# A change to a kernel

A Trainium2 kernel in raw Bass. Each change is traced through the code before it is run; then its result is given, and at the end why.

## The inputs

From the reference program:

~~~python
D_MODEL = 1024
BATCH = 1
SEQ = 512
DEPTH = 2
DEC_BATCH = 1
DEC_SEQ = 32
PAST_LEN = 128
CHUNK = 64
N_MIXERS = 2
N_POOL_LAYERS = (DEPTH + 1) // 2
N_ATTN_LAYERS = DEPTH // 2
POOL_WINDOWS = (2, 4, 8, 16)
N_POOL_GROUPS = 4
POOL_GROUP = D_MODEL // N_POOL_GROUPS
POOL_HIST = max(POOL_WINDOWS) - 1
N_HEADS = 16
HEAD_DIM = D_MODEL // N_HEADS
LEFT_CHUNKS = 8
BAND_CHUNKS = LEFT_CHUNKS + 1
REL_MAX = 256
N_REL = CHUNK + REL_MAX
N_GROUPS = 4
EXPERTS_PER_GROUP = 8
N_EXPERTS = N_GROUPS * EXPERTS_PER_GROUP
TOP_K = 2
D_EXPERT = D_MODEL // 2
MOE_BLOCK = 128
EPS = 1e-6
kernel_name = "streaming_pool_bandattn_hmoe"
f32 = jnp.float32
_drawn_inputs = setup_inputs
def setup_inputs(seed: int = 0) -> dict:
    key = jax.random.key(seed)
    ks = jax.random.split(key, 24)
    def nrm(k, shape, scale):
        return scale * jax.random.normal(k, shape, f32)
    kv_keep = min(LEFT_CHUNKS * CHUNK, PAST_LEN)
    return {
        "x_prompt": nrm(ks[0], (BATCH, SEQ, D_MODEL), 1.0),
        "x_sample": nrm(ks[1], (DEC_BATCH, DEC_SEQ, D_MODEL), 1.0),
        "cache_pool": nrm(ks[2], (N_POOL_LAYERS, DEC_BATCH, POOL_HIST, D_MODEL), 1.0),
        "cache_k": nrm(ks[3], (N_ATTN_LAYERS, DEC_BATCH, kv_keep, N_HEADS, HEAD_DIM), 1.0),
        "cache_v": nrm(ks[4], (N_ATTN_LAYERS, DEC_BATCH, kv_keep, N_HEADS, HEAD_DIM), 1.0),
        "norm_mix": 1.0 + nrm(ks[5], (DEPTH, D_MODEL), 0.02),
        "norm_ffn": 1.0 + nrm(ks[6], (DEPTH, D_MODEL), 0.02),
        "pool_w": nrm(ks[7], (N_POOL_LAYERS, N_POOL_GROUPS, POOL_GROUP, POOL_GROUP), POOL_GROUP ** -0.5),
        "pool_scale": 0.3 + nrm(ks[8], (N_POOL_LAYERS, D_MODEL), 0.05),
        "attn_w_qkv": nrm(ks[9], (N_ATTN_LAYERS, D_MODEL, 3 * D_MODEL), D_MODEL ** -0.5),
        "attn_w_o": nrm(ks[10], (N_ATTN_LAYERS, D_MODEL, D_MODEL), D_MODEL ** -0.5),
        "attn_q_gain": 1.0 + nrm(ks[11], (N_ATTN_LAYERS, HEAD_DIM), 0.02),
        "attn_k_gain": 1.0 + nrm(ks[12], (N_ATTN_LAYERS, HEAD_DIM), 0.02),
        "attn_rel_bias": nrm(ks[13], (N_ATTN_LAYERS, N_HEADS, N_REL), 0.1),
        "moe_w_r1": nrm(ks[14], (DEPTH, D_MODEL, N_GROUPS), D_MODEL ** -0.5),
        "moe_b_r1": nrm(ks[15], (DEPTH, N_GROUPS), 0.01),
        "moe_w_r2": nrm(ks[16], (DEPTH, N_GROUPS, D_MODEL, EXPERTS_PER_GROUP), D_MODEL ** -0.5),
        "moe_b_r2": nrm(ks[17], (DEPTH, N_GROUPS, EXPERTS_PER_GROUP), 0.01),
        "moe_w_gate": nrm(ks[18], (DEPTH, N_EXPERTS, D_MODEL, D_EXPERT), D_MODEL ** -0.5),
        "moe_w_up": nrm(ks[19], (DEPTH, N_EXPERTS, D_MODEL, D_EXPERT), D_MODEL ** -0.5),
        "moe_w_down": nrm(ks[20], (DEPTH, N_EXPERTS, D_EXPERT, D_MODEL), D_EXPERT ** -0.5),
    }
def setup_inputs(seed=0):
    import zlib
    import numpy as np
    out = dict(_drawn_inputs(seed))
    spreads = {}
    factors = {'attn_q_gain': 6.623, 'attn_k_gain': 3.13, 'moe_b_r1': 3.589, 'attn_rel_bias': 2.718}
    for name, (base, spread) in spreads.items():
        noise = np.random.default_rng([zlib.crc32(name.encode()), seed]).standard_normal(out[name].shape)
        drawn = base * np.exp(spread * noise) if base else spread * noise
        out[name] = __import__('jax').numpy.asarray(drawn.astype(out[name].dtype))
    for name, factor in factors.items():
        out[name] = (out[name] * factor).astype(out[name].dtype)
    return out
~~~

## The kernel

This version passes the check below. Parts that the changes do not touch are left out, as marked.

~~~python
from contextlib import ExitStack
import numpy as np
import concourse.bass as bass
from concourse import mybir
P = 128
F32 = mybir.dt.float32
F32R = mybir.dt.float32r
I32 = mybir.dt.int32
ALU = mybir.AluOpType
ACT = mybir.ActivationFunctionType
AX = mybir.AxisListType
EPS = 1e-6
POOL_WINDOWS = (2, 4, 8, 16)
HIST = max(POOL_WINDOWS) - 1
HALO = 16
BLK = 64
NEG = -1e30
PAD = 4096.0
# ... lines 19 to 24 stand in the diff
        a = np.asarray(a, np.float32)
        if a.ndim == 1:
            a = np.broadcast_to(a, (P, a.size))
        a = a.reshape(P, -1)
        at = sum(x.shape[1] for x in parts)
        cols[name] = (at, a.shape[1])
        parts.append(a)
    p = np.arange(P)
    put("before", p[:, None] < p[None, :])
    put("ones", np.ones((P, P)))
# ... lines 35 to 40 stand in the diff
        inside = (d >= 0) & (d < w)
        bands += [inside / np.float32(w) - np.eye(P),
                  inside / np.minimum(p + 1, w)[None, :].astype(np.float32) - np.eye(P)]
        put(f"band_halo{g}", ((d + P < w)[:, :HALO]) / np.float32(w))
        with_history = np.zeros((P, SS), np.float32)
# ... lines 46 to 48 left out
    tok = np.arange(NT)[None, :] * P + p[:, None]
# ... lines 50 to 63 left out
def encoder(nc, A, O, cols):
    S, D = A["x_prompt"].shape[1:]
    SS = A["x_sample"].shape[1]
    T = S + SS
    NT = -(-T // P)
    ROWS = [P] * (NT - 1) + [SS]
    assert S == (NT - 1) * P and SS == 32 and T == S + SS
    KT = D // P
    NH, HD = A["cache_k"].shape[3:]
    PAIRS = NH // 2
    KEEP = A["cache_k"].shape[2]
    L, NEXP, _, FE = A["moe_w_gate"].shape
    FT = FE // P
    NG = A["moe_w_r1"].shape[2]
    EPG = A["moe_w_r2"].shape[3]
    NR = NG + NEXP
# ... lines 80 to 82 left out
    PW = D // len(POOL_WINDOWS)
    XROWS = T
    SLOTS = 3
    QUARTERS = 4
    SLOT = KT * 512
    QUART = SLOT // QUARTERS
# ... lines 89 to 92 left out
    with ctx:
        def sb(name, shape, dt=F32):
            return ctx.enter_context(nc.sbuf_tensor(name, shape, dt))
        def sem(name):
            return ctx.enter_context(nc.semaphore(name))
        def per_layer(name):
            return [sem(f"{name}_{l}") for l in range(L)]
# ... lines 100 to 119 left out
        gain = sb("gain", [P, D])
# ... lines 121 to 126 left out
        rstd = sb("rstd", [P, 4, NT])
# ... lines 128 to 133 left out
        gcol_first = [sb(f"gcol_first{u}", [BLK, 1], I32) for u in range(2)]
        gcol = sb("gcol", [P, 1], I32)
        ps = ctx.enter_context(nc.psum_tensor("ps", [P, 8, 512], F32))
        def const(name, rows=P):
            at, n = cols[name]
            return cst[0:rows, at:at + n]
# ... lines 140 to 143 left out
        xg = nat[:, 0:D]
# ... lines 145 to 148 left out
        qk_flat = qk[:, :, :].rearrange("p a n -> p (a n)")
        qT = qk[:, 0, :].rearrange("p (c t) -> p c t", c=PAIRS)
        kT = qk[:, 1, :].rearrange("p (c t) -> p c t", c=PAIRS)
        rows_h = qk_flat[:, 0:NT * D].rearrange("p (i d) -> p i d", i=NT)
        at = NT * D
# ... lines 154 to 158 left out
        silu = nat[0:BLK, 4 * D:4 * D + FE]
# ... lines 160 to 164 left out
        att_gain = qk_flat[:, 2 * KT * T - 2 * D:2 * KT * T - D]
        pool_gain = qk_flat[:, 0:D]
# ... lines 167 to 173 stand in the diff
        FIRST = 2
        taken = {"nat": 2 * D, "qk": route_at}
        def scratch(where, *shape):
            n = int(np.prod(shape))
            flat = nat[:, :] if where == "nat" else qk_flat
# ... lines 179 to 209 left out
        r["S"] = nc.alloc_sbuf_tensor_at("slot_rows", [P, PT, BLK], F32R, offset=nat_at + 4 * D)[:, :, :]
        r["Vi"] = nc.alloc_sbuf_tensor_at("index_rows", [P, 2, NT, NB], F32R, offset=gain_at)[:, :, :, :]
# ... lines 212 to 222 stand in the diff
        IOTA = D - T
        iota = [ffn_gain[:, T:D], gain[:, T:T + T - IOTA]]
        assert P < IOTA < T and T + T - IOTA <= D
        hT_route = third_pair[:, 0, :].rearrange("p (k t) -> p k t", k=KT)
        oT = hT_route
# ... lines 228 to 232 left out
        rw_groups = xT_flat[:, 0:KT * NG]
        rw_experts = xT_flat[:, KT * NG:KT * NR].rearrange("p (g n) -> p g n", g=NG)
        early_rows = third_pair[:, 1, :]
        def route_row(i):
            a = early_rows[:, i * D:(i + 1) * D] if i < NT - 1 else xT_flat
            return a[0:ROWS[i], :]
# ... lines 239 to 245 left out
        BIASES = 3
# ... lines 247 to 260 left out
        consts_in = sem("consts_in")
# ... lines 262 to 268 stand in the diff
        gate_in = [sem(f"gate_in{s}") for s in range(BUFFERS)]
# ... lines 270 to 275 left out
        dve_own = sem("dve_own")
        std_ready = sem("std_ready")
        h_ready = sem("h_ready")
# ... lines 279 to 281 left out
        x_mixed = per_layer("x_mixed")
        rows_out = sem("rows_out")
        hT_ps = sem("hT_ps")
        hT_hi_sb = sem("hT_hi_sb")
        hT_sb = sem("hT_sb")
# ... lines 287 to 292 stand in the diff
        chosen = sem("chosen")
# ... lines 294 to 303 left out
        gcol_set = per_layer("gcol_set")
# ... lines 305 to 317 stand in the diff
        gu_ps = sem("gu_ps")
        y_ps = sem("y_ps")
        y_lo = per_layer("y_lo")
        y_hi = per_layer("y_hi")
# ... lines 322 to 379 left out
        def tok(i):
            return slice(i * P, i * P + ROWS[i])
# ... lines 382 to 392 left out
        XT_BANK, HT_BANK, GU_BANK, Y_BANK = 0, 1, 2, 3
        S_BANK, PT_BANK, OT_BANK, WO_BANK = 0, 4, 6, 7
# ... lines 395 to 401 stand in the diff
        PROMPT_UNITS = PAIRS * TILES
# ... lines 403 to 413 left out
        def turn(ph, i):
            return TILES - 1 - i if ph == 3 and i < TILES else i
# ... lines 416 to 432 left out
        def wait_product(eng, piece, i):
            if i < NT - 2:
                eng.wait_ge(raw_ps, piece * (NT - 2) + i + 1)
            elif i == NT - 2:
                eng.wait_ge(quarters_used, QUARTERS * (piece + 1))
# ... lines 438 to 444 stand in the diff
            return NT * (EXPERT_PAIRS - 2) + i + 1
        block = ctx.enter_context(nc.Block())
        @block.sync
        def _(sp):
            def load_x(i):
                sp.dma_start(x[0:ROWS[i], i, :], x_source(i)).then_inc(x_in[i], 16)
            load_x(0)
            sp.dma_start(cst[:, :], A["consts"]).then_inc(consts_in, 16)
# ... lines 453 to 461 stand in the diff
            def weights(w, e):
# ... lines 463 to 469 left out
            for l in range(L):
# ... lines 471 to 478 left out
                if l == 0:
                    load_gate(l, 1, 1)
                    load_up(l, 1, 1)
                    sp.wait_ge(x_mixed[0], NT)
# ... lines 483 to 486 left out
                else:
                    sp.wait_ge(att_y, 2 * NT)
                    load_gate(l, 1, 1)
                    load_up(l, 1, 1)
# ... lines 491 to 497 stand in the diff
                    sp.wait_ge(part_gu_ps, (QUARTERS - 1) * l + q + 1)
                    for to, w in ((gate_slots[0], wg), (up_slots[0], wu)):
                        sp.dma_start(to[:, part], weights(w, 3 + l * NEXP)[:, part]).then_inc(parts_in, 16)
                part = slice((QUARTERS - 1) * QUART, SLOT)
                sp.wait_ge(gu_ps, l * NEXP + 1)
                sp.dma_start(gate_slots[0][:, part], weights(wg, 3 + l * NEXP)[:, part]).then_inc(gate_in[0], 16)
                sp.dma_start(up_slots[0][:, part], weights(wu, 3 + l * NEXP)[:, part]).then_inc(up_in[0], 16)
# ... lines 505 to 544 left out
                if l == 0:
# ... lines 546 to 558 left out
                    for i in range(NT):
# ... lines 560 to 562 left out
                        sp.dma_start(dst, v_nat[0:ROWS[i], i, half]).then_inc(v_second_out, 16)
# ... lines 564 to 573 left out
        def _(pool):
            def load_router(l):
                pool.dma_start(rw_groups, A["moe_w_r1"][l].rearrange("(p k) g -> p (k g)", k=KT)).then_inc(router_in[l], 16)
# ... lines 577 to 582 stand in the diff
                return pool.indirect_dma_start(
                    out=out, out_offset=None, in_=xn_dram[l],
                    in_offset=bass.IndirectOffsetOnAxis(ap=cols, axis=0),
                    bounds_check=XROWS - 1, oob_is_err=False)
            def gather_pair(l, m):
# ... lines 588 to 592 left out
                rows_in(l, xg, gcol[:, :]).then_inc(gathered[l], 16)
            def experts(l):
                pool.wait_ge(x_mixed[l], NT)
# ... lines 596 to 598 left out
                pool.memset(xg, 0.0).then_inc(zeroed, 1)
# ... lines 600 to 606 stand in the diff
                gather_pair(l, 1)
# ... lines 608 to 610 left out
                with pool.If(n_ovf > 0):
                    pool.wait_ge(gathered[l], 16 * EXPERT_PAIRS)
                    pool.wait_ge(xT_ps[l], EXPERT_PAIRS + 1)
                    with pool.Fori(0, n_ovf) as j:
# ... lines 615 to 618 left out
                        rows_in(l, xg[0:BLK, :], gcol_first[0][:, :]).then_inc(o_gathered[l], 16)
# ... lines 620 to 633 stand in the diff
            pack_router(0)
# ... lines 635 to 639 left out
            for m in range(units):
                j, i = divmod(m, NT)
                n = ROWS[i]
                if m == 0:
                    pool.wait_ge(qk_gain_in, 32)
                    pool.tensor_scalar(qk_gain[:, 0, :], qk_gain[:, 0, :], float(HD) ** -0.5, None,
                                       ALU.mult).then_inc(gain_scaled, 1)
# ... lines 647 to 694 left out
        def _(act):
            own = [0]
            def link(ins):
                own[0] += 1
                ins.then_inc(act_own, 1)
                act.wait_ge(act_own, own[0])
            def root_mean_square(ph, i, out):
                n = ROWS[i]
                link(act.activation(out, x[0:n, i, :], ACT.Square, accum_out=ssq[0:n, ph, i:i + 1]))
                act.activation(std[0:n, ph, i:i + 1], ssq[0:n, ph, i:i + 1], ACT.Sqrt,
                               bias=const("eps", n), scale=1.0 / D).then_inc(std_ready, 1)
# ... lines 706 to 735 left out
            def delta_out(i):
# ... lines 737 to 741 left out
                act.activation(dT[i % 2][:, :, 0:n],
                               ps[:, b:b + 2, :].rearrange("p b (c t) -> p (b c) t", c=4)[:, :, 0:n],
                               ACT.Copy).then_inc(delta_sb, 1)
            def row_squares(l, i):
                act.wait_ge(x_mixed[l], turn(1 + 2 * l, i) + 1)
                root_mean_square(1 + 2 * l, i, route_row(i))
            def store_row(l, i):
                ph = 1 + 2 * l
                act.wait_ge(h_ready, ph * NT + turn(ph, i) + 1)
                act.dma_start(xn_dram[l][i * P:i * P + ROWS[i], :], route_row(i)).then_inc(xn_stored[l], 16)
            def first_chunks(l, i):
# ... lines 753 to 761 stand in the diff
                act.wait_ge(route_exp_in, l * 2 + 2)
# ... lines 763 to 766 left out
            act.dma_start(ffn_gain[:, :], A["norm_ffn"][0:1, :].broadcast_to((P, D))).then_inc(ffn_gain_in, 16)
# ... lines 768 to 771 left out
            for i in range(1, NT):
                row_squares(0, i - 1)
                if i + 1 < NT:
                    delta_out(i + 1)
                if i == 1:
# ... lines 777 to 790 stand in the diff
            def xT_pair(l, half):
                act.wait_ge(xT_ps[l], half + 3)
                act.activation(xT[:, 1, :], ps[:, Y_BANK, :], ACT.Copy).then_inc(xT_sb[l], 1)
                act.activation(xT[:, 0, :], ps[:, XT_BANK, :], ACT.Copy).then_inc(xT_sb[l], 1)
# ... lines 795 to 800 left out
            def y_out(l, j, v, pairs, stage, bank=Y_BANK):
# ... lines 802 to 804 left out
                act.activation(y_high[v], ps[:, bank, :], ACT.Copy).then_inc(y_hi[l], 1)
            def experts(l):
                xT_first(l, 0)
                def body(b, par, half, stage):
# ... lines 809 to 811 left out
                        hidT_out(l, b - 1)
# ... lines 813 to 819 stand in the diff
                        xT_pair(l, half)
# ... lines 821 to 823 left out
                with act.If(n_ovf > 0):
                    with act.Fori(0, n_ovf) as j:
                        act.wait_ge(o_pe[l], j * 4 + 1)
                        act.activation(xT[:, 0, :], ps[:, XT_BANK, :], ACT.Copy).then_inc(o_act[l], 1)
                        act.wait_ge(o_pe[l], j * 4 + 2)
                        act.activation(silu, ps[BLK:P, GU_BANK, :], ACT.Silu).then_inc(o_act[l], 1)
# ... lines 830 to 832 left out
                        act.activation(y_high[2], ps[:, Y_BANK, :], ACT.Copy).then_inc(o_act[l], 1)
# ... lines 834 to 840 stand in the diff
            route_exps(0)
            experts(0)
            for k in range(2):
                src = A["attn_q_gain" if k == 0 else "attn_k_gain"]
                act.dma_start(qk_gain[:, k, :], src[0:1, :].broadcast_to((P, HD))).then_inc(qk_gain_in, 16)
# ... lines 846 to 877 left out
            def head_roots(m):
# ... lines 879 to 881 left out
                act.activation(qstat[0:n, c + 8:c + 16], qstat[0:n, c:c + 8], ACT.Sqrt,
                               bias=const("eps", n), scale=1.0 / HD).then_inc(q_std, 1)
# ... lines 884 to 905 left out
            EARLY_HEADS = 2
            for j in range(QKV_PIECES):
# ... lines 908 to 926 left out
                if j < QKV_PIECES - 2:
                    done = EARLY_HEADS if j == 0 else 0
# ... lines 929 to 977 left out
            for t in range(UNITS + 4):
# ... lines 979 to 987 left out
                if t == UNITS:
                    load_sqrt_table()
                    act.wait_ge(act_own, own[0])
                    act.activation(std[:, 3, 1:TILES], ssq[:, 3, 1:TILES], ACT.Sqrt, bias=const("eps"),
                                   scale=1.0 / D).then_inc(std_ready, TILES - 1)
# ... lines 993 to 1008 stand in the diff
                act.wait_ge(z_sb[1], finished(i))
                dst = O[0][0, i * P:(i + 1) * P, :] if i < NT - 1 else O[1][0]
                act.dma_start(dst, x[0:ROWS[i], i, :]).then_inc(rows_out, 16)
        @block.vector
        def _(dve):
            own = [0]
            def link(ins):
                own[0] += 1
                ins.then_inc(dve_own, 1)
                dve.wait_ge(dve_own, own[0])
# ... lines 1019 to 1023 left out
            def normalise(ph, i, out, g):
                n = ROWS[i]
                dve.wait_ge(std_ready, ph * NT + turn(ph, i) + 1)
                link(V.reciprocal(rstd[0:n, ph, i:i + 1], std[0:n, ph, i:i + 1]))
                scaled_rows(ph, i, out, g)
# ... lines 1029 to 1033 left out
            def transpose_out(ph, i):
                n = ROWS[i]
                b = transposed_bank(ph, i)
                if i == NT - 1:
                    dve.wait_ge(hT_ps, (ph - 1) * NT + i + 1)
                    V.tensor_copy(hT_sample[:, KT // 2:KT, 0:SS],
                                  ps[:, b + 1, :].rearrange("p (c t) -> p c t", c=4)[:, :, 0:n]).then_inc(hT_sb, 1)
                    return
                dve.wait_ge(hT_hi_sb, (ph - 1) * NT + i + 1)
                V.tensor_tensor(hT_lo[:, :, tok(i)], ps[:, b:b + 2, :].rearrange("p b (c t) -> p (b c) t", c=4)[:, :, 0:n],
# ... lines 1044 to 1053 stand in the diff
                normalise(1 + 2 * l, i, route_row(i), ffn_gain)
            def last_chunks(l, i):
# ... lines 1056 to 1080 stand in the diff
                ph = 1 + 2 * l
                lg = r["logit"]
                if l == 0:
                    dve.wait_ge(rows_out, 32)
# ... lines 1085 to 1102 stand in the diff
                sx = (P, NT, NEXP)
                link(V.reduce_max(r["m1"], l1, AX.X))
                ins = V.tensor_tensor(r["d1"], l1, bc(r["m1"], sg, 2), ALU.subtract)
                ins.then_inc(route_exp_in, 1)
# ... lines 1107 to 1129 left out
                for k in range(2):
                    a4 = r[f"a{k}"].unsqueeze(2).broadcast_to((P, NT, NG, EPG))
                    ins = V.tensor_tensor(r["A"][:, k, :, :].rearrange("p i (g e) -> p i g e", g=NG), a4, oh4, ALU.mult)
# ... lines 1133 to 1135 left out
                V.tensor_tensor(r["first"].rearrange("p (k i) b -> p k i b", k=2), r["A"][:, :, :, 0:FIRST],
                                bc(token, (P, 2, NT, FIRST), 3), ALU.mult)
# ... lines 1138 to 1145 left out
                link(V.tensor_tensor(tmp[:, 0, :, :].rearrange("p (k i) e -> p k i e", k=2), r["A"],
                                     bc(ranks, (P, 2, NT, NEXP), 1), ALU.mult))
                link(V.reduce_sum(pos, tmp[:, 0, :, :], AX.X))
                V.tensor_tensor(r["S"], bc(pos, so, 2), bc(const("iota_slot"), so, 1),
                                ALU.is_equal).then_inc(slots_ready, 1)
# ... lines 1151 to 1179 left out
                V.tensor_tensor(r["S"], bc(r["slot"], so, 2), bc(const("iota_slot"), so, 1), ALU.is_equal)
# ... lines 1181 to 1213 left out
            def count_tokens():
                link(V.tensor_tensor_scan(out=iota[0][:, 0:P], data0=f32(counting[:, 1, :]), data1=f32(counting[:, 1, :]),
                                          initial=-1.0, op0=ALU.mult, op1=ALU.add))
                for first in range(P, T, P):
                    for part, at in ((iota[0], 0), (iota[1], IOTA)):
                        lo, hi = max(first, at), min(first + P, at + part.shape[1])
                        if lo < hi:
                            ins = V.tensor_scalar(part[:, lo - at:hi - at], iota[0][:, lo - first:hi - first],
# ... lines 1222 to 1243 left out
            def experts(l):
                def body(b, par, half, stage):
# ... lines 1246 to 1251 left out
                        count_tokens()
# ... lines 1253 to 1259 stand in the diff
                        dve.wait_ge(hidT_ps[l], b)
                    gated(b, silu, hidden).then_inc(hidden_sb[l], 1)
# ... lines 1262 to 1267 left out
                with dve.If(n_ovf > 0):
                    with dve.Fori(0, n_ovf) as j:
                        dve.wait_ge(o_act[l], j * 4 + 2)
                        gated(j + NEXP, silu, o_hidden_rows).then_inc(o_hidden[l], 1)
# ... lines 1272 to 1274 left out
                        for i in range(NT):
                            dve.wait_ge(o_z_ps[l], j * NT + (i + 1))
# ... lines 1277 to 1283 stand in the diff
                dve.wait_ge(hidT_ps[l], NEXP)
                one_hot(NEXP - 1, 3).then_inc(hot_set[l], 1)
                y_out(l, NEXP - 2, 2, EXPERT_PAIRS - 2, NEXP - 2)
                y_out(l, NEXP - 1, 3, EXPERT_PAIRS - 2, NEXP - 1, GU_BANK)
# ... lines 1288 to 1343 left out
            EARLY_HEADS = 2
            for j in range(QKV_PIECES):
# ... lines 1346 to 1353 left out
                if j < QKV_PIECES - 2:
                    done = EARLY_HEADS if j == 0 else 0
# ... lines 1356 to 1365 left out
            def biased(t):
# ... lines 1367 to 1374 left out
                for hd in range(unit_heads(t)):
                    bias = (bias_pair[t % BIASES][:, hd, 512 - n:512] if t < PROMPT_UNITS
# ... lines 1377 to 1394 left out
            def add_product(i, hf):
# ... lines 1396 to 1398 left out
                bank = WO_BANK if i < TILES else WO_SAMPLE_BANKS[hf]
                V.tensor_tensor(x[0:n, i, half], x[0:n, i, half], ps[0:n, bank, :],
                                ALU.add).then_inc(x_mixed[1] if hf == 1 else x_half, 1)
            for t in range(UNITS + 4):
# ... lines 1403 to 1410 left out
                if t == UNITS + 1:
                    dve.wait_ge(std_ready, 3 * NT + TILES - 1)
                    dve.wait_ge(ffn_gain_in, 32)
                    link(V.reciprocal(rstd[:, 3, 1:TILES], std[:, 3, 1:TILES]))
# ... lines 1415 to 1425 stand in the diff
            for i in range(NT):
                last_add(1, i)
        @block.tensor
        def _(pe):
            mm = nc.tensor.matmul
# ... lines 1431 to 1433 left out
            def split_product(out, x_hi, x_lo, w_h, w_l, start, stop):
                mm(out, x_hi, w_h, start=start, stop=False)
                mm(out, x_lo, w_h, start=False, stop=False)
                return mm(out, x_hi, w_l, start=False, stop=stop)
# ... lines 1438 to 1450 stand in the diff
                                               src[:, k, :], ident[0:n, 0:n])
                last.then_inc(hT_ps, 1)
# ... lines 1453 to 1457 left out
            def deltas(i):
                n = ROWS[i]
                pe.wait_ge(h_ready, i + 1)
                if i >= 2:
# ... lines 1462 to 1470 stand in the diff
                    out = ps[:, 2 * (i % 2) + c // 4, 128 * (c % 4):128 * (c % 4) + n]
                    if i == NT - 1:
                        rows = SS + HIST
                        last = mm(out, pool_h[0:rows, i, at], const(f"band_sample{g}", rows), start=True, stop=True)
# ... lines 1475 to 1482 left out
            for i in range(NT):
# ... lines 1484 to 1498 stand in the diff
                        last = mm(out, dT[i % 2][:, 2 * g + k, 0:n], band_w[:, 2 * g + k, :], start=(k == 0), stop=(k == 1))
# ... lines 1500 to 1534 stand in the diff
                mm(ps[:, 0, 0:NT * NEXP], counting[:, 0, :], M.rearrange("p i e -> p (i e)"), start=True, stop=True,
# ... lines 1536 to 1543 left out
                table(ps[0:BLK, FIRST_BANK, 0:FIRST], r["S"], r["first"]).then_inc(first_ps, 1)
# ... lines 1545 to 1599 left out
            def experts(l):
# ... lines 1601 to 1624 left out
                def body(b, par, half, s, turn, stage):
# ... lines 1626 to 1668 left out
                    if stage:
                        if par:
# ... lines 1671 to 1677 stand in the diff
                        pe.wait_ge(table_sb, l + 1)
# ... lines 1679 to 1944 left out
            for t in range(UNITS + 4):
# ... lines 1946 to 1951 left out
                if 0 <= t - 3 < UNITS:
# ... lines 1953 to 1958 stand in the diff
            experts(1)
_INS = ["x_prompt", "x_sample", "cache_pool", "cache_k", "cache_v", "norm_mix", "norm_ffn", "pool_w", "pool_scale",
        "attn_w_qkv", "attn_w_o", "attn_q_gain", "attn_k_gain", "moe_w_r1", "moe_b_r1", "moe_w_r2", "moe_b_r2",
        "moe_w_gate", "moe_w_up", "moe_w_down"]
def kernel(**inputs):
# ... lines 1964 to 1975 left out
    B, S, D = inputs["x_prompt"].shape
    SS = inputs["x_sample"].shape[1]
    T = S + SS
    NEXP = inputs["moe_w_gate"].shape[1]
    NG, _, EPG = inputs["moe_w_r2"].shape[1:]
# ... lines 1981 to 1983 left out
    consts, bands, cols = shape_constants(T, -(-T // P), NEXP + (2 * T - 1) // BLK, NEXP, EPG, NG)
    give("consts", consts)
    give("bands", bands)
    NH, HD = inputs["cache_k"].shape[3:]
# ... lines 1988 to 1994 left out
~~~

## The check

Each version is built for the chip and then run in the instruction-level simulator with its race detector on. The run must end, and the outputs must be finite and agree with the reference within bounds. A version can fail by a data race, a semaphore race, a deadlock, NaN or inf, wrong values, a read of memory that it has not written, or a refusal by the build. The simulator fills memory that was never written with NaN and refuses most reads of bytes that still belong to an earlier tile. The race detector takes semaphore waits and drains, with what follows from them, as order. Queue order serves between TensorE's matmuls and transposes, except in the row-tile case below; on another engine it does not order a compute instruction's write after an earlier compute instruction's read, whatever the distance. It also counts as data races, when nothing orders them, two engines on one PSUM bank and 32-partition quadrant, reads included; two matmuls from different row tiles of one tiling mode into one bank and quadrant; and two Pool instructions in which different Q7 cores both read or both write the same 16 partitions, the cores being counted from each operand's start partition. A wait on an engine's compute instruction covers its earlier compute instructions. Most reads of SBUF or PSUM bytes last written under another tensor's name are refused, padding included.

## Change 1, to the kernel above

~~~diff
--- before.py
+++ after.py
@@ -19,6 +19,7 @@
 CHUNK = 64
 REL_MAX = 256
 def shape_constants(T, NT, NB, NEXP, EPG, NG):
+    NR = NG + NEXP
     cols, parts = {}, []
     SS = T - (NT - 1) * P
     def put(name, a):
@@ -35,6 +36,7 @@
     put("ident", np.eye(P))
     put("flip", np.eye(P)[::-1])
     put("fold", p[:, None] % SS == np.arange(SS)[None, :])
+    put("both_groups", p[:, None] % (P // 2) == np.arange(NR)[None, :])
     d = p[None, :] - p[:, None]
     bands = []
     for g, w in enumerate(POOL_WINDOWS):
@@ -167,7 +169,6 @@
         pool_scale = qk_flat[:, D:2 * D]
         band_w = qk_flat[:, 3 * D:3 * D + 2 * PW * len(POOL_WINDOWS)].rearrange(
             "p (c n) -> p c n", c=2 * len(POOL_WINDOWS))
-        y_tmp = qk_flat[:, 3 * D + 2 * PW * len(POOL_WINDOWS):4 * D + 2 * PW * len(POOL_WINDOWS)]
         dT_at = 4 * D + 2 * PW * len(POOL_WINDOWS)
         dT = [qk_flat[:, dT_at + u * D:dT_at + (u + 1) * D].rearrange("p (c t) -> p c t", c=KT) for u in range(2)]
         assert dT_at + 2 * D <= 2 * KT * T
@@ -212,11 +213,13 @@
         r["tmp2"] = gain[:, PT * NB:PT * NB + max(PT * NB, OVF * NEXP)]
         assert PT * BLK <= D and PT * NB + max(PT * NB, OVF * NEXP) <= D
         r["bias"] = sb("router_bias", [P, NR])[:, :]
-        LOGIT_COLS = 104
+        LOGIT_COLS = P // 2
         rw_all = sb("rw", [P, KT * NR + LOGIT_COLS - NR])
         rw = rw_all[:, 0:KT * NR].rearrange("p (k c) -> p k c", k=KT)
+        router_gain = sb("router_gain", [P, KT])
         ffn_gain_at = -(-nc.sbuf_base // 32) * 32
         ffn_gain = sb("ffn_gain", [P, D])
+        logitsT = gain[:, 0:NT * P]
         r["tmp"] = ffn_gain[:, 0:max(2 * PT * NEXP, NEXP * STEPS, OVF * NEXP)]
         hot = [nc.alloc_sbuf_tensor_at(f"hot{u}", [P, T], F32R, offset=(ffn_gain_at, gain_at, xT_at, nat_at + 16 * D)[u])[:, :]
                for u in range(4)]
@@ -262,7 +265,7 @@
         bands_in = sem("bands_in")
         pool_gain_in = sem("pool_gain_in")
         pool_maps_in = sem("pool_maps_in")
-        pool_scale_in = sem("pool_scale_in")
+        maps_scaled = sem("maps_scaled")
         gain_in = sem("gain_in")
         router_in = per_layer("router_in")
         piece_in = [sem(f"piece_in{s}") for s in range(SLOTS)]
@@ -287,6 +290,8 @@
         xn_stored = per_layer("xn_stored")
         ffn_gain_in = sem("ffn_gain_in")
         rw_set = sem("rw_set")
+        logitsT_ps = sem("logitsT_ps")
+        logitsT_sb = sem("logitsT_sb")
         logit_ps = sem("logit_ps")
         route_exp_in = sem("route_exp_in")
         route_exp = sem("route_exp")
@@ -305,13 +310,13 @@
         hot_set = per_layer("hot_set")
         z_ps = per_layer("z_ps")
         z_sb = per_layer("z_sb")
-        first_in = per_layer("first_in")
+        first_in = sem("first_in")
         gathered = per_layer("gathered")
         xT_ps = per_layer("xT_ps")
         xT_sb = per_layer("xT_sb")
         hidT_ps = per_layer("hidT_ps")
         hidT_sb = per_layer("hidT_sb")
-        silu_sb = per_layer("silu_sb")
+        silu_sb = sem("silu_sb")
         hidden_sb = per_layer("hidden_sb")
         last_in = sem("last_in")
         last_down_in = sem("last_down_in")
@@ -395,7 +400,7 @@
         WO_SAMPLE_BANKS = (7, 5)
         RAW_BANKS, QKT_BANK = 6, 6
         QK_TILES = [(0, 1), (2, 3), (4,)]
-        LOGIT_BANKS, INDEX_BANK, TABLE_BANK = (6, 4), 1, 3
+        LOGITST_BANKS, LOGIT_BANKS, INDEX_BANK, TABLE_BANK = ((6, 7), (4, 6)), ((4, 5), (5, 7)), 1, 3
         FIRST_BANK, SPARE_BANK = 5, 4
         Z_BANKS = (4, 6)
         TILES = NT - 1
@@ -438,7 +443,23 @@
             else:
                 eng.wait_ge(sample_sum, piece + 1)
         def transposed_bank(ph, i):
-            return QKT_BANK if ph == 2 else 2 * (turn(ph, i) % 2)
+            if ph == 2:
+                return QKT_BANK
+            return 2 * ((turn(ph, i) + 1) % 2) if ph == 1 else 2 * (turn(ph, i) % 2)
+        ROUTE_PARTS = [range(NT - 2), range(NT - 2, NT)]
+        def route_tiles(l, part):
+            return [i for i in range(NT) if turn(1 + 2 * l, i) in ROUTE_PARTS[part]]
+        def route_cols(ph, i):
+            at = turn(ph, i) * P
+            return slice(at, at + ROWS[i])
+        def part_cols(part):
+            at = ROUTE_PARTS[part]
+            return slice(at[0] * P, min(T, (at[-1] + 1) * P))
+        def scale_maps(eng, groups):
+            first, last = 2 * groups[0], 2 * groups[-1] + 2
+            maps = band_w[:, first:last, :].rearrange("p (g k) n -> p g k n", k=2)
+            scale = pool_scale[:, first // 2 * PW:last // 2 * PW].rearrange("p (g n) -> p g n", n=PW)
+            return eng.tensor_tensor(maps, maps, scale.unsqueeze(2).broadcast_to((P, len(groups), 2, PW)), ALU.mult)
         EXPERT_PAIRS = NEXP // 2
         LAST_BANKS = (4, 6, 0, 2, 4)
         def finished(i):
@@ -453,9 +474,9 @@
             sp.dma_start(pool_gain, A["norm_mix"][0:1, :].broadcast_to((P, D))).then_inc(pool_gain_in, 16)
             sp.dma_start(gain[:, :], A["bands"]).then_inc(bands_in, 16)
             load_x(1)
+            sp.dma_start(pool_scale, A["pool_scale"][0:1, :].broadcast_to((P, D))).then_inc(pool_maps_in, 16)
             sp.dma_start(band_w, A["pool_w"][0].rearrange("g (k p) n -> p (g k) n", p=P)).then_inc(pool_maps_in, 16)
             load_x(2)
-            sp.dma_start(pool_scale, A["pool_scale"][0:1, :].broadcast_to((P, D))).then_inc(pool_scale_in, 16)
             load_x(3)
             load_x(4)
             sp.dma_start(pool_h[SS:SS + HIST, NT - 1, :], A["cache_pool"][0, 0]).then_inc(hist_in, 16)
@@ -491,7 +512,7 @@
                     sp.wait_ge(xn_stored[l], 16 * NT)
                 sp.wait_ge(logit_ps, 2 * (l + 1))
                 load_gate(l, 2, 2)
-                sp.wait_ge(first_in[l], 16)
+                sp.wait_ge(first_in, 16 * (l + 1))
                 load_up(l, 2, 2)
                 for q in range(QUARTERS - 1):
                     part = slice(q * QUART, (q + 1) * QUART)
@@ -577,6 +598,7 @@
                 for g in range(NG):
                     pool.dma_start(rw_experts[:, g, :],
                                    A["moe_w_r2"][l, g].rearrange("(p k) e -> p (k e)", k=KT)).then_inc(router_in[l], 16)
+                pool.dma_start(router_gain[:, :], A["norm_ffn"][l].rearrange("(p k) -> p k", k=KT)).then_inc(router_in[l], 16)
                 pool.dma_start(r["bias"][:, 0:NG], A["moe_b_r1"][l:l + 1, :].broadcast_to((P, NG))).then_inc(router_in[l], 16)
                 pool.dma_start(r["bias"][:, NG:NR], A["moe_b_r2"][l:l + 1].rearrange("o g e -> o (g e)").broadcast_to((P, NEXP))).then_inc(router_in[l], 16)
             def rows_in(l, out, cols):
@@ -600,7 +622,7 @@
                 pool.wait_ge(zeroed, l + 1)
                 pool.wait_ge(xn_stored[l], 16 * NT)
                 pool.wait_ge(gcol_set[l], 1)
-                rows_in(l, xg[0:BLK, :], gcol_first[0][:, :]).then_inc(first_in[l], 16)
+                rows_in(l, xg[0:BLK, :], gcol_first[0][:, :]).then_inc(first_in, 16)
                 pool.wait_ge(gcol_set[l], 2)
                 rows_in(l, xg[BLK:P, :], gcol_first[1][:, :]).then_inc(gathered[l], 16)
                 pool.wait_ge(table_sb, l + 1)
@@ -620,14 +642,21 @@
                         pool.wait_ge(o_pe[l], j * 4 + 2)
                         pool.sem_inc(wait_carrier, 1)
             def pack_router(l):
-                pool.wait_ge(router_in[l], 16 * (NG + 3))
-                pool.tensor_copy(rw[:, :, 0:NG], rw_groups.rearrange("p (k g) -> p k g", k=KT))
-                pool.tensor_copy(rw[:, :, NG:NR].rearrange("p k (g e) -> p g k e", g=NG),
-                                 rw_experts.rearrange("p g (k e) -> p g k e", k=KT)).then_inc(rw_set, 1)
+                pool.wait_ge(router_in[l], 16 * (NG + 4))
+                by = router_gain[:, :]
+                pool.tensor_tensor(rw[:, :, 0:NG], rw_groups.rearrange("p (k g) -> p k g", k=KT),
+                                   by.unsqueeze(2).broadcast_to((P, KT, NG)), ALU.mult)
+                for g in range(NG):
+                    last = pool.tensor_tensor(rw[:, :, NG + g * EPG:NG + (g + 1) * EPG],
+                                              rw_experts[:, g, :].rearrange("p (k e) -> p k e", k=KT),
+                                              by.unsqueeze(2).broadcast_to((P, KT, EPG)), ALU.mult)
+                last.then_inc(rw_set, 1)
             pool.memset(rw_all[:, KT * NR:], 0.0)
             pool.wait_ge(consts_in, 16)
             pool.tensor_copy(counting[:, 0, :], const("before"))
             pool.tensor_copy(counting[:, 1, :], const("ones"))
+            pool.wait_ge(pool_maps_in, 32)
+            scale_maps(pool, range(2, 4)).then_inc(maps_scaled, 1)
             pool.wait_ge(x_in[NT - 1], 16)
             pool.wait_ge(delta_ps, 1)
             load_router(0)
@@ -753,9 +782,19 @@
                 n = ROWS[i]
                 ph = 1 + 2 * l
                 act.wait_ge(hT_ps, (ph - 1) * NT + turn(ph, i) + 1)
-                act.activation(hT_route[:, 0:KT // 2, i * P:i * P + n],
+                act.activation(hT_route[:, 0:KT // 2, route_cols(ph, i)],
                                ps[:, transposed_bank(ph, i), :].rearrange("p (c t) -> p c t", c=4)[:, :, 0:n],
                                ACT.Copy).then_inc(hT_hi_sb, 1)
+            def sample_chunks(l):
+                first_chunks(l, NT - 1)
+                act.activation(hT_route[:, KT // 2:KT, route_cols(1 + 2 * l, NT - 1)],
+                               ps[:, transposed_bank(1 + 2 * l, NT - 1) + 1, :].rearrange("p (c t) -> p c t", c=4)[:, :, 0:SS],
+                               ACT.Copy).then_inc(hT_sb, 1)
+            def logitsT_out(l, part):
+                act.wait_ge(logitsT_ps, 2 * l + part + 1)
+                cols = part_cols(part)
+                act.activation(logitsT[:, cols], ps[:, LOGITST_BANKS[l][part], 0:cols.stop - cols.start],
+                               ACT.Copy).then_inc(logitsT_sb, 1)
             def route_exps(l):
                 act.wait_ge(route_exp_in, l * 2 + 1)
                 act.activation(r["e1"], r["d1"], ACT.Exp).then_inc(route_exp, 1)
@@ -777,14 +816,13 @@
                     act.wait_ge(h_ready, NT)
                     act.dma_start(O[2][0, 0], pool_h[P - HIST:P, NT - 2, :]).then_inc(rows_out, 16)
                     act.dma_start(O[3][0, 0], pool_h[SS - HIST:SS, NT - 1, :]).then_inc(rows_out, 16)
-                if i >= 2:
-                    store_row(0, i - 2)
-                    first_chunks(0, i - 2)
-            for i in range(NT - 1, NT + 1):
-                if i < NT:
-                    row_squares(0, i)
+                first_chunks(0, i - 1)
                 store_row(0, i - 1)
-                first_chunks(0, i - 1)
+            row_squares(0, NT - 1)
+            logitsT_out(0, 0)
+            sample_chunks(0)
+            store_row(0, NT - 1)
+            logitsT_out(0, 1)
             def xT_first(l, b):
                 act.wait_ge(xT_ps[l], b + 1)
                 act.activation(xT[:, b, :], ps[:, XT_BANK, :], ACT.Copy).then_inc(xT_sb[l], 1)
@@ -813,7 +851,7 @@
                     act.wait_ge(gu_ps, b + (l * NEXP + 1))
                     if stage:
                         act.wait_ge(hidden_sb[l], b)
-                    act.activation(silu, ps[BLK:P, GU_BANK, :], ACT.Silu).then_inc(silu_sb[l], 1)
+                    act.activation(silu, ps[BLK:P, GU_BANK, :], ACT.Silu).then_inc(silu_sb, 1)
                     if stage == 0:
                         xT_first(l, 1)
                     elif par:
@@ -834,7 +872,7 @@
                 hidT_out(l, NEXP - 2)
                 act.wait_ge(gu_ps, (l + 1) * NEXP)
                 act.wait_ge(hidden_sb[l], NEXP - 1)
-                act.activation(silu, ps[BLK:P, GU_BANK, :], ACT.Silu).then_inc(silu_sb[l], 1)
+                act.activation(silu, ps[BLK:P, GU_BANK, :], ACT.Silu).then_inc(silu_sb, 1)
                 hidT_out(l, NEXP - 1, hidT_last)
                 y_out(l, NEXP - 2, 2, EXPERT_PAIRS - 2, NEXP - 2)
                 y_out(l, NEXP - 1, 3, EXPERT_PAIRS - 2, NEXP - 1, GU_BANK)
@@ -993,16 +1031,19 @@
             oT_out(UNITS - 1)
             for i in range(TILES - 1, 0, -1):
                 store_row(1, i)
+            first_chunks(1, TILES - 1)
             row_squares(1, 0)
             for hf in range(2):
                 wo_stack_out(hf)
-            first_chunks(1, TILES - 1)
+            first_chunks(1, TILES - 2)
+            row_squares(1, NT - 1)
+            first_chunks(1, TILES - 3)
+            sample_chunks(1)
             store_row(1, 0)
-            row_squares(1, NT - 1)
-            for i in range(TILES - 2, -1, -1):
-                first_chunks(1, i)
+            logitsT_out(1, 0)
+            first_chunks(1, 0)
             store_row(1, NT - 1)
-            first_chunks(1, NT - 1)
+            logitsT_out(1, 1)
             route_exps(1)
             experts(1)
             for i in range(NT):
@@ -1044,10 +1085,13 @@
                                 f32(hT_hi[:, :, tok(i)]), ALU.subtract).then_inc(hT_sb, 1)
             V.memset(spare[:, 0:1], 1.0).then_inc(spare_set, 1)
             V.memset(xT_flat, 0.0).then_inc(spare_set, 1)
+            link(V.memset(rstd[:, :, :], 1.0))
             dve.wait_ge(pool_gain_in, 16)
             for i in range(NT):
                 normalise(0, i, pool_h[0:ROWS[i], i, :], pool_gain)
-            dve.wait_ge(pool_scale_in, 16)
+                if i == 1:
+                    dve.wait_ge(pool_maps_in, 32)
+                    scale_maps(V, range(2)).then_inc(maps_scaled, 1)
             def row_normalised(l, i):
                 if i == 0:
                     dve.wait_ge(ffn_gain_in, 16 * (l + 1))
@@ -1056,25 +1100,19 @@
                 n = ROWS[i]
                 ph = 1 + 2 * l
                 dve.wait_ge(hT_ps, (ph - 1) * NT + turn(ph, i) + 1)
-                V.tensor_copy(hT_route[:, KT // 2:KT, i * P:i * P + n],
+                V.tensor_copy(hT_route[:, KT // 2:KT, route_cols(ph, i)],
                               ps[:, transposed_bank(ph, i) + 1, :].rearrange("p (c t) -> p c t", c=4)[:, :, 0:n]
                               ).then_inc(hT_sb, 1)
             for i in range(NT):
                 n = ROWS[i]
                 dve.wait_ge(pool_y, i + 1)
                 b = 4 + 2 * (i % 2)
-                link(V.tensor_tensor(y_tmp[0:n, :], ps[0:n, b:b + 2, :].rearrange("p b c -> p (b c)"),
-                                     pool_scale[0:n, :], ALU.mult))
-                ins = V.tensor_tensor(x[0:n, i, :], x[0:n, i, :], y_tmp[0:n, :], ALU.add)
+                ins = V.tensor_tensor(x[0:n, i, :], x[0:n, i, :], ps[0:n, b:b + 2, :].rearrange("p b c -> p (b c)"), ALU.add)
                 ins.then_inc(x_mixed[0], 1)
                 dve.wait_ge(x_mixed[0], i + 1)
+                row_normalised(0, i)
                 if i + 1 < NT:
-                    if i >= 1:
-                        last_chunks(0, i - 1)
-                    row_normalised(0, i)
-            last_chunks(0, NT - 2)
-            row_normalised(0, NT - 1)
-            last_chunks(0, NT - 1)
+                    last_chunks(0, i)
             def bc(a, shape, axis):
                 return a.unsqueeze(axis).broadcast_to(shape)
             def route(l):
@@ -1085,18 +1123,14 @@
                 else:
                     dve.wait_ge(v_out, 16 * NT)
                     dve.wait_ge(v_second_out, 16 * NT)
-                link(V.memset(lg, 0.0))
-                full = NT - 1
-                if l == 1:
-                    for i in (1, 0, full):
-                        last_chunks(1, i)
-                dve.wait_ge(logit_ps, 2 * l + 1)
-                V.tensor_tensor(lg[:, 0:full, :],
-                                ps[:, LOGIT_BANKS[l], 0:full * LOGIT_COLS].rearrange("p (i c) -> p i c", i=full)[:, :, 0:NR],
-                                bc(r["bias"], (P, full, NR), 1), ALU.add)
-                dve.wait_ge(logit_ps, 2 * l + 2)
-                link(V.tensor_tensor(lg[0:SS, full, :], ps[0:SS, LOGIT_BANKS[l] + 1, 0:NR], r["bias"][0:SS, :],
-                                     ALU.add))
+                for part in range(2):
+                    lg_ps = ps[:, LOGIT_BANKS[l][part], 0:NT * NR].rearrange("p (i c) -> p i c", i=NT)
+                    tiles = route_tiles(l, part)
+                    n, by = len(tiles), tiles[1] - tiles[0]
+                    at = slice(tiles[0], tiles[-1] + 1, by)
+                    dve.wait_ge(logit_ps, 2 * l + part + 1)
+                    link(V.tensor_tensor(lg[:, at, :], lg_ps[:, at, :], bc(rstd[:, ph, at], (P, n, NR), 2), ALU.mult))
+                    link(V.tensor_tensor(lg[:, at, :], lg[:, at, :], bc(r["bias"], (P, n, NR), 1), ALU.add))
                 l1 = lg[:, :, 0:NG]
                 sg = (P, NT, NG)
                 se = (P, NT, EPG)
@@ -1253,7 +1287,7 @@
                     if not par and stage >= 2:
                         one_hot(b - 2, 0)
                         one_hot(b - 1, 1).then_inc(hot_set[l], 1)
-                    dve.wait_ge(silu_sb[l], b + 1)
+                    dve.wait_ge(silu_sb, b + (l * NEXP + 1))
                     if stage == 0:
                         dve.wait_ge(table_sb, l + 1)
                     else:
@@ -1277,7 +1311,7 @@
                             if i == NT - 1:
                                 one_hot(NEXP - 4, 0)
                             add_rows(i, Z_BANKS[i % 2]).then_inc(o_z_sb[l], 1)
-                dve.wait_ge(silu_sb[l], NEXP)
+                dve.wait_ge(silu_sb, (l + 1) * NEXP)
                 dve.wait_ge(hidT_ps[l], NEXP - 1)
                 gated(NEXP - 1, silu, hidden).then_inc(hidden_sb[l], 1)
                 one_hot(NEXP - 2, 2).then_inc(hot_set[l], 1)
@@ -1415,11 +1449,13 @@
                 if t > UNITS:
                     i = TILES - 1 - (t - UNITS - 1)
                     scaled_rows(3, i, route_row(i), ffn_gain)
-            normalise(3, 0, route_row(0), ffn_gain)
             last_chunks(1, TILES - 1)
+            last_chunks(1, TILES - 2)
             add_product(NT - 1, 0)
             add_product(NT - 1, 1)
-            last_chunks(1, TILES - 2)
+            last_chunks(1, TILES - 3)
+            normalise(3, 0, route_row(0), ffn_gain)
+            last_chunks(1, 0)
             normalise(3, NT - 1, route_row(NT - 1), ffn_gain)
             route(1)
             experts(1)
@@ -1438,13 +1474,16 @@
             def transposes(ph, i):
                 n = ROWS[i]
                 at = turn(ph, i)
-                pe.wait_ge(h_ready, ph * NT + at + 1)
+                if ph == 2:
+                    pe.wait_ge(h_ready, ph * NT + at + 1)
+                else:
+                    pe.wait_ge(x_mixed[ph // 2], at + 1)
                 behind = 1 if ph == 2 else 2
                 if at >= behind:
                     pe.wait_ge(hT_hi_sb, (ph - 1) * NT + at - behind + 1)
                     pe.wait_ge(hT_sb, (ph - 1) * NT + at - behind + 1)
                 b = transposed_bank(ph, i)
-                row = rows_h[0:n, i, :] if ph == 2 else route_row(i)
+                row = rows_h[0:n, i, :] if ph == 2 else x[0:n, i, :]
                 src = row.rearrange("p (c k) -> p k c", k=KT)
                 for k in range(KT):
                     last = nc.tensor.transpose(ps[:, b + k // 4, 128 * (k % 4):128 * (k % 4) + n],
@@ -1462,9 +1501,9 @@
                     pe.wait_ge(delta_sb, i - 1)
                 if i == NT - 1:
                     pe.wait_ge(hist_in, 16)
-                if i >= 4:
-                    pe.wait_ge(hT_hi_sb, i - 3)
-                    pe.wait_ge(hT_sb, i - 3)
+                if i >= 3:
+                    pe.wait_ge(hT_hi_sb, i - 2)
+                    pe.wait_ge(hT_sb, i - 2)
                 for c in range(KT):
                     g = c * P // PW
                     at = slice(c * P, (c + 1) * P)
@@ -1484,15 +1523,13 @@
                 if i + 1 < NT:
                     deltas(i + 1)
                 if i == 0:
-                    pe.wait_ge(pool_maps_in, 16)
+                    pe.wait_ge(maps_scaled, 2)
                 if i == NT - 1:
                     pe.wait_ge(rw_set, 1)
                 n = ROWS[i]
                 pe.wait_ge(delta_sb, i + 1)
-                if i >= 2:
-                    transposes(1, i - 2)
-                if i >= 2:
-                    pe.wait_ge(x_mixed[0], i - 1)
+                if i >= 1:
+                    transposes(1, i - 1)
                 for g in range(len(POOL_WINDOWS)):
                     out = ps[0:n, 4 + 2 * (i % 2) + g // 2, PW * (g % 2):PW * (g % 2 + 1)]
                     for k in range(2):
@@ -1500,35 +1537,41 @@
                 last.then_inc(pool_y, 1)
             def route(l):
                 ph = 1 + 2 * l
-                def logits(i):
-                    n = ROWS[i]
-                    pe.wait_ge(hT_hi_sb, (ph - 1) * NT + turn(ph, i) + 1)
-                    pe.wait_ge(hT_sb, (ph - 1) * NT + turn(ph, i) + 1)
-                    bank, at = LOGIT_BANKS[l] + (i == NT - 1), i % (NT - 1) * LOGIT_COLS
+                def logits_by_column(part):
+                    done = (ph - 1) * NT + ROUTE_PARTS[part][-1] + 1
+                    pe.wait_ge(hT_hi_sb, done)
+                    pe.wait_ge(hT_sb, done)
+                    cols = part_cols(part)
                     for k in range(KT):
-                        last = mm(ps[0:n, bank, at:at + LOGIT_COLS], hT_route[:, k, tok(i)],
-                                  rw_all[:, k * NR:k * NR + LOGIT_COLS], start=(k == 0), stop=(k == KT - 1))
-                    if i == NT - 1 or i == (NT - 2 if l == 0 else 0):
-                        last.then_inc(logit_ps, 1)
+                        at = k % 2 * LOGIT_COLS
+                        last = mm(ps[at:at + LOGIT_COLS, LOGITST_BANKS[l][part], 0:cols.stop - cols.start],
+                                  rw_all[:, k * NR:k * NR + LOGIT_COLS], hT_route[:, k, cols],
+                                  start=(k < 2), stop=(k >= KT - 2))
+                    last.then_inc(logitsT_ps, 1)
+                def logits(part):
+                    pe.wait_ge(logitsT_sb, 2 * l + part + 1)
+                    for i in route_tiles(l, part):
+                        at = turn(ph, i) * P
+                        last = mm(ps[:, LOGIT_BANKS[l][part], i * NR:(i + 1) * NR], logitsT[:, at:at + P], const("both_groups"),
+                                  start=True, stop=True)
+                    last.then_inc(logit_ps, 1)
                 pe.wait_ge(rw_set, l + 1)
                 if l == 0:
                     pe.wait_ge(x_mixed[0], NT - 1)
-                    for i in range(NT - 2):
-                        logits(i)
-                    transposes(ph, NT - 2)
-                    logits(NT - 2)
+                    logits_by_column(0)
                     transposes(ph, NT - 1)
-                    logits(NT - 1)
+                    logits(0)
                 else:
-                    transposes(ph, TILES - 1)
+                    transposes(ph, TILES - 2)
                     for hf in range(2):
                         sample_fold(hf)
-                    for i in range(TILES - 2, -1, -1):
-                        transposes(ph, i)
-                        logits(i + 1)
+                    transposes(ph, TILES - 3)
+                    transposes(ph, 0)
+                    logits_by_column(0)
                     transposes(ph, NT - 1)
                     logits(0)
-                    logits(NT - 1)
+                logits_by_column(1)
+                logits(1)
                 keep_busy(6, 0, ident, some)
                 pe.wait_ge(chosen, l + 1)
                 M = r["M"]
@@ -1671,7 +1714,7 @@
                             pe.wait_ge(xT_sb[l], b + 2)
                         down_block(b - 1, (s - 1) % BUFFERS, turn - (s == 0), stage - 1)
                 keep_busy(6, SPARE_BANK, ident, some)
-                pe.wait_ge(first_in[l], 16)
+                pe.wait_ge(first_in, 16 * (l + 1))
                 block_transposes(0).then_inc(xT_ps[l], 1)
                 for b in range(BLOCKS_PEELED):
                     if b == 1:
@@ -1953,6 +1996,7 @@
                     values(t - 3)
                 if products_at(t) is not None:
                     tile_product(*products_at(t))
+            transposes(3, TILES - 1)
             for hf in range(2):
                 sample_product(hf)
             route(1)
~~~

### Trace

1. The hunks, in diff order.
   - Consts: `both_groups`, [128, 36].
   - `y_tmp` removed.
   - `LOGIT_COLS` 104 to 64, `router_gain` added, `logitsT = gain[:, 0:640]`.
   - Semaphores: `maps_scaled`, `logitsT_ps` and `logitsT_sb` added; `first_in` and `silu_sb` become one each; `pool_scale_in` goes.
   - Banks: logitsT (6,7)/(4,6), logits (4,5)/(5,7); ph 1 transposes change parity.
   - Helpers: `route_cols`, `part_cols`, `scale_maps`.
   - SP: `pool_scale` now counts in `pool_maps_in`.
   - Pool: scales the router and half of the pool maps.
   - ACT: sample chunks and logitsT copies, new order.
   - DVE: `rstd` memset, half of the maps, `x` add straight from PSUM, `rstd` applied to the logits.
   - PE: transposes raw `x`, logits by column, new order.

2. Sizes. NT=5, T=544, KT=8, NR=36. `rw_all` has 288+28=316 columns; k=7 reads 252:316, which fits. The tail 288:316 is memset by Pool before `rw_set`. Rows 36..63 of each half are products with the next k's weights, finite, and `both_groups` has zeros there. SBUF changes by +144+32-160 bytes per partition before padding.

3. Router algebra. `src` takes element c*8+k; `rw_groups` and `router_gain` both use `(p k)`. Raw x times gain times weight, then `rstd`, equals the old logit. DMAs per layer: 1+4+1+2=8, and Pool waits `16 * (NG + 4)`=128. Can reloading `router_gain` for layer 1 race with the first pack? The router DMA also replaces `r["bias"]`, read by DVE only after `logit_ps`, which follows `rw_set`; the exact place of the second load is left out.

4. Pool maps. The two DMAs give 32 and both engines wait for 32. DVE scales blocks 0..3, Pool 4..7, disjoint. `maps_scaled` totals 2 and PE waits 2, so neither increment alone meets it. The operands have three free dimensions, and the scale repeats with step 0 over k. All are in SBUF, legal for Pool. The DVE scaling follows `normalise(0, 1)`, while PE asks only for h_ready 2 before this wait. No cycle.

5. Layer 0 PSUM. `deltas(0)` uses banks 0,1; `deltas(1)` 2,3. At i=1, `delta_sb` 2 precedes `transposes(1, 0)` into 2,3. At i=2, `deltas(3)` into 2,3 waits hT 1 on both semaphores. At i=3, `deltas(4)` into 0,1 waits hT 2, covering transpose 1. At i=4, `transposes(1, 3)` follows `delta_sb` 5. The removed `x_mixed[0]` wait is replaced by a stronger one inside `transposes(1, i-1)`: value i, against i-1 before.

6. Layer 0 progress. ACT at i=1 needs x_mixed 1, delta_ps 3 and hT_ps 1; PE gives all three at its i=1 without needing ACT beyond `x_squares(4)`. At i=3, `deltas(4)` needs hT 2, given by ACT's and DVE's turn for tile 1, before `delta_out(4)`. At the end, logitsT part 0 needs x_mixed 4 and hT 3; ACT then meets hT_ps 5, which needs x_mixed 5 and hT 3. It ends.

7. `hT_sb` is now raised by DVE and by ACT. Can an ACT increment meet a wait meant for DVE? The ACT increment needs hT_ps 5, issued after PE passed hT_sb 3. The next wait is 5, needing all five. In layer 1, `transposes(3, 4)` first waits 13, all DVE's; the next is 15. The same holds for `hT_hi_sb`, although ACT takes the sample before tile 0. The detector finds no ambiguous wait.

8. Logit matmuls. Part 0 has 384 columns, part 1 has 160. Outputs start at partitions 0 and 64: two column tiles with K=128, so not different row tiles. `start=(k < 2)` opens each half once; the Trainium skill's PSUM page says clearing is per bank and written quadrants, so the halves do not clear each other. Layer 0: bank 6 is free by x_mixed 4, bank 4 by x_mixed 5, waited in `transposes(1, 4)`. Bank 7 is free, and bank 5 likewise.

9. `logits` for the sample reads `logitsT[:, 512:640]`, while ACT writes only to 544. Who wrote 544:640? In layer 0 the `bands` DMA fills all of `gain`, which PE read earlier. For layer 1 the two printed aliases at `gain_at` are `hot1`, ending at column 544, and `index_rows`, 2*5*48=480 columns. `iota[1]` is written through `gain` itself. So the padding keeps the name `gain` in the printed code; some allocations are left out. The values are finite. Sample rows 32..127 of `lg` now carry finite values instead of bias-free zeros; `rstd` is 1.0 there from the memset. Zeros would also have made one-hots, so a mask must already drop these rows; its line is left out.

10. Overwriting `gain` in layer 0: `logitsT_out` waits for a PE instruction after all `deltas`, the readers of the bands. DVE overwrites `gain` only after both `logit_ps` values, which cover the PE reads.

11. Layer 1: `oT` is the same memory as `hT_route`. `transposes(3, 3)` is now issued before `sample_product`, so can ACT overwrite its input? Turns 0..2 go to columns 0:384; the sample's are 512:544. Tile products reading 0:512 are ahead of the transpose on PE, and hT_ps covers them. Columns 512:544 are written after hT_ps 15, issued after `sample_product`. Closed by these columns and this order.

12. Layer 1 progress. ACT: chunks 3, then squares of row 0 (x_mixed 4), stack out, chunks 2. PE: transpose 3, sample product, transpose 2, fold, transpose 1 (hT 11), transpose 0 (hT 12), part 0 (hT 13). DVE: chunks 3 and 2, both adds, chunks 1, normalise row 0, chunks 0. `transposes(3, 4)` needs x_mixed 5 and hT 13, both met. ACT's sample copy precedes its tile 0 copy but needs only that transpose. `row_squares(1, 4)` overwrites `xT_flat` after the fold, itself behind `rw_set` 2, so the router staging has been read.

13. Layer 1 banks. Logits part 0 goes to bank 5 and part 1 to bank 7, after x_mixed 5, which ends DVE's reads of both. logitsT uses 4 and 6, former attention banks; their evacuation lines are left out, but the sample output depends on them. `keep_busy` on bank 0 follows hT 15.

14. DVE routing. Layer 1 part 1 is tiles [0, 4] with step 4, shapes [P, 2, 36]. Both operations are linked. Each instruction has one PSUM input at most; so has the new `x` add. `rstd` comes from linked reciprocals.

15. Merged semaphores. `silu_sb` gains 32 per layer and waits use b+l*32+1. `first_in` gains 16 per layer, the second after the first was awaited. Neither is ambiguous.

16. No fault is certain. The riskiest access is the read of `gain[:, 544:640]` as sample padding, closed by the `bands` DMA and the 544-column end of `hot1`. Next is `oT` against `hT_route`, closed by the columns and the order of step 11. The forecast is a pass, with remaining risk in the left-out aliases and mask.

Verdict before the run: it passes the check (chance of passing: 77 in 100).

### Result

The version passed the check. It also gave the right result on a Trainium2 chip.

## Why change 1 passed

A near version failed with a data race:

~~~text
PsumBankConflict: PSUM bank conflict (core 0): PE WRITE(ps) and the earlier DVE READ(ps) both use PSUM bank 5, partitions 0-31, and nothing orders them: the earlier instruction is DVE instruction #34 and engine PE is only synchronized with DVE instructions through #33.
Prior Instruction I-1926 : DVE TensorTensor wait:S[logit_ps]>=1 out=[dt.float32@nat_set+3004:[[5120, 128], [1, 108]]] in=[dt.float32@ps_set+2560:[[4096, 128], [1, 108]], dt.float32@rstd_set+5:[[20, 128], [1, 3], [0, 36]]] op=AluOpType.mult  update:S[dve_own]++1
[cut]
~~~

From that version to this one:

~~~diff
--- before.py
+++ after.py
@@ -401,5 +401,5 @@
         RAW_BANKS, QKT_BANK = 6, 6
         QK_TILES = [(0, 1), (2, 3), (4,)]
-        LOGITST_BANKS, LOGIT_BANK, INDEX_BANK, TABLE_BANK = ((6, 7), (4, 6)), 5, 1, 3
+        LOGITST_BANKS, LOGIT_BANKS, INDEX_BANK, TABLE_BANK = ((6, 7), (4, 6)), ((4, 5), (5, 7)), 1, 3
         FIRST_BANK, SPARE_BANK = 5, 4
         Z_BANKS = (4, 6)
@@ -1124,6 +1124,6 @@
                     dve.wait_ge(v_out, 16 * NT)
                     dve.wait_ge(v_second_out, 16 * NT)
-                lg_ps = ps[:, LOGIT_BANK, 0:NT * NR].rearrange("p (i c) -> p i c", i=NT)
                 for part in range(2):
+                    lg_ps = ps[:, LOGIT_BANKS[l][part], 0:NT * NR].rearrange("p (i c) -> p i c", i=NT)
                     tiles = route_tiles(l, part)
                     n, by = len(tiles), tiles[1] - tiles[0]
@@ -1553,5 +1553,5 @@
                     for i in route_tiles(l, part):
                         at = turn(ph, i) * P
-                        last = mm(ps[:, LOGIT_BANK, i * NR:(i + 1) * NR], logitsT[:, at:at + P], const("both_groups"),
+                        last = mm(ps[:, LOGIT_BANKS[l][part], i * NR:(i + 1) * NR], logitsT[:, at:at + P], const("both_groups"),
                                   start=True, stop=True)
                     last.then_inc(logit_ps, 1)
~~~

The easiest place to break is the handover between the two logit parts. After `logit_ps` reaches 1, DVE multiplies part 0 out of PSUM. PE meanwhile goes on to `logits_by_column(1)` and `logits(1)`, whose waits are on `hT_hi_sb`, `hT_sb` and `logitsT_sb`. None of them covers that multiply.

The near version kept both parts in `LOGIT_BANK` 5. Its message shows this pair: a DVE read at `ps_set+2560`, which is 5*512, over 108 = 3*36 columns, waiting `logit_ps` >= 1, against a later PE write on bank 5. PE was synchronized only through DVE #33, and the read was #34. The columns of the two parts differ, but by the PSUM page and the message the unit is bank and 32-partition quadrant.

`LOGIT_BANKS` = `((4, 5), (5, 7))` removes the overlap. In layer 0 DVE reads bank 4 while PE fills 7 (transposed logits) and 5. In layer 1 it reads 5 while PE fills 6 and 7. The first logit write to 4 or 5 in layer 0 is behind `x_mixed[0]` at 5, waited in `transposes(ph, NT - 1)`. That ends DVE's `pool_y` reads of tile 4. In layer 1 `x_mixed[1]` at 5 does the same for the sample adds in 7 and 5. PE's later rank matmuls wait for `chosen`, and the matmuls that reuse the logit banks come behind them.

The trace in hindsight. The forecast was right. One clause of step 6 is false: PE does not give `x_mixed` 1 at its i=1. DVE raises it after `pool_y` 1, which PE gives at its i=0, and PE itself waits for it in `transposes(1, 0)`. The conclusion of the step, that layer 0 ends, stands. Steps 8 and 13 carry the decision only in part. They show the logit banks free before their first writes, but never test DVE's part 0 read against PE's part 1 writes, which is the near version's fault. Separate banks close it.

Step 9 rested on left-out allocations and a guessed mask for the sample's padding rows. Step 3 rested on where the second router load stands, and step 13 on the evacuation of banks 4 and 6. The passing check and the right chip result settle these doubts for this kernel and these inputs, without showing the lines.

To carry over. When one PSUM result is split into parts so that a reader starts after the first, check that the producer's next writes go to other banks or 32-partition quadrants, or wait for that read; disjoint columns of one bank and quadrant do not separate them.
